# A change to a kernel

A Trainium2 kernel in Tile for eight cores. Each change is traced through the code before it is run; then its result is given, and at the end why.

## The inputs

From the reference program:

~~~python
D_MODEL = 1024
BATCH = 1
SEQ = 512
DEPTH = 1
NSA_HEADS = 16
NSA_KV_GROUPS = 4
NSA_Q_PER_GROUP = NSA_HEADS // NSA_KV_GROUPS
NSA_HEAD_DIM = 64
CMP_BLOCK = 32
CMP_STRIDE = 16
CMP_HIDDEN = 4 * NSA_HEAD_DIM
SEL_BLOCK = 64
SEL_TOPK = 8
WINDOW = 512
Q_BLOCK = 64
SSM_D_INNER = 2 * D_MODEL
SSM_HEAD_DIM = 64
SSM_HEADS = SSM_D_INNER // SSM_HEAD_DIM
SSM_GROUPS = 4
SSM_STATE = 128
SSM_CONV = 4
SSM_CHUNK = 128
FFN_HIDDEN = 2816
FFN_CONV = 3
Q_W = NSA_HEADS * NSA_HEAD_DIM
KV_W = NSA_KV_GROUPS * NSA_HEAD_DIM
NSA_GATE_W = 3 * NSA_HEADS
SSM_BC_W = SSM_GROUPS * SSM_STATE
SSM_XBC_W = SSM_D_INNER + 2 * SSM_BC_W
IN_SIZES = (Q_W, KV_W, KV_W, KV_W, KV_W, KV_W, KV_W, NSA_GATE_W, SSM_D_INNER, SSM_XBC_W, SSM_HEADS, D_MODEL, D_MODEL)
IN_W = Q_W + 6 * KV_W + NSA_GATE_W + SSM_D_INNER + SSM_XBC_W + SSM_HEADS + 2 * D_MODEL
EPS = 1e-6
NEG_INF = -1e30
kernel_name = 'hybrid_nsa_ssd_convglu_block'
~~~

The reference program's inputs, by name, type and shape, before any split over the cores:

~~~text
x: bfloat16 [1, 512, 1024]
norm1_w: bfloat16 [1, 1024]
w_in: bfloat16 [1, 1024, 9808]
nsa_q_gain: bfloat16 [1, 64]
nsa_k_gain: bfloat16 [1, 3, 64]
cmp_pe_k: bfloat16 [1, 32, 64]
cmp_pe_v: bfloat16 [1, 32, 64]
cmp_wk1: bfloat16 [1, 2048, 256]
cmp_wk2: bfloat16 [1, 256, 64]
cmp_wv1: bfloat16 [1, 2048, 256]
cmp_wv2: bfloat16 [1, 256, 64]
ssm_conv_w: bfloat16 [1, 4, 3072]
ssm_conv_b: bfloat16 [1, 3072]
ssm_dt_bias: bfloat16 [1, 32]
ssm_a_log: bfloat16 [1, 32]
ssm_d: bfloat16 [1, 32]
ssm_norm_w: bfloat16 [1, 2048]
w_proj_a: bfloat16 [1, 1024, 1024]
w_proj_b: bfloat16 [1, 2048, 1024]
w_out: bfloat16 [1, 1024, 1024]
norm2_w: bfloat16 [1, 1024]
ffn_w_up: bfloat16 [1, 1024, 5632]
ffn_conv_w: bfloat16 [1, 3, 5632]
ffn_conv_b: bfloat16 [1, 5632]
ffn_w_down: bfloat16 [1, 2816, 1024]
~~~

## The kernel

This version passes the check below. Parts that the changes do not touch are left out, as marked.

~~~python
import numpy as np
import ml_dtypes
import concourse.bass as bass
from concourse import mybir
from concourse.kernels.custom_comms.mesh import tile_mesh_allgather_device, tile_mesh_alltoall_device
BF = mybir.dt.bfloat16
F32 = mybir.dt.float32
AF = mybir.ActivationFunctionType
ALU = mybir.AluOpType
AX = mybir.AxisListType
NEG = -1e30
EPS = 1e-6
def input_shard_spec():
    return {}
def _consts():
    bf = ml_dtypes.bfloat16
    i = np.arange(128)
    ident = np.eye(128)
    m1 = np.where(i[None, :] > i[:, None], NEG, 0.0)
    tgt = (i[:, None] > i[None, :]).astype(float)
    tle = (i[:, None] <= i[None, :]).astype(float)
    ones = np.ones((128, 128))
    bd = (i[:, None] // 64 == i[None, :] // 64).astype(float)
# ... lines 24 to 50 left out
def kernel(tc, ins, outs):
# ... lines 52 to 54 left out
    sy = nc.sync
    V, A, PE, PL = nc.vector, nc.scalar, nc.tensor, nc.gpsimd
    SET_LN = "natural_log_exp_and_others"
# ... lines 58 to 63 left out
    w_in = ins["w_in"][0]
    gates = {}
    def gated(key, out, in_):
        d = sy.dma_start(out=out, in_=in_)
        gates.setdefault(key, []).append(d)
    def open_gate(key, inst):
        for d in gates[key]:
            tc.add_manual_dep(d.ins, inst.ins.name, mybir.DependencyInfo(mybir.DependencyClass.Sync, mybir.DependencyReason.DATA))
    g_kc, g_b, g_a = "kc", "b", "a"
    def a2a(dst, src):
        tile_mesh_alltoall_device(tc, dst, src, "R p S f -> S p R f", replica_groups=G8)
# ... lines 75 to 81 stand in the diff
        pe2 = e2.enter_context(tc.tile_pool(name="e2", bufs=1, side="right", reuse_waits="tile"))
        wk = e2.enter_context(tc.tile_pool(name="wk", bufs=2, side="right", reuse_waits="tile"))
        psA = st.enter_context(tc.tile_pool(name="psA", bufs=6, space=bass.MemoryType.PSUM))
        psB = st.enter_context(tc.tile_pool(name="psB", bufs=2, space=bass.MemoryType.PSUM))
        def T(shape, dt, name):
            return sb.tile(shape, dt, name=name)
        def T1(shape, dt, name):
            return pe1.tile(shape, dt, name=name)
        def T2(shape, dt, name):
            return pe2.tile(shape, dt, name=name)
        def bank(pool=psA, tag="bk"):
            return pool.tile([128, 512], F32, name="bk", tag=tag)
        xt = T1([128, 4, 1024], BF, "xt")
        xs_ap = ins["x"][0].rearrange("(t p) d -> p t d", p=128)
        cb = T([128, 7 * 128], BF, "cb")
        A.dma_start(out=cb[:, 0:128], in_=bigd[:, 0:128])
        for t in range(4):
            (sy if t % 2 else A).dma_start(out=xt[:, t, :], in_=xs_ap[:, t, :])
        ident, m1, tgt, tle, ones, bd, cm1 = [cb[:, 128 * i:128 * i + 128] for i in range(7)]
        PM = T([128, 128], BF, "PM")
        PL.memset(PM[:], 0.0)
        R = {"n1w": 0, "kg": 8, "qg": 9, "pe": 10}
        PC = T([5, 512], BF, "PC")
        sy.dma_start(out=PM[0:8, :], in_=ins["norm1_w"][0].rearrange("(k p) -> k p", p=128))
        psp = sy.partition_id()
        par = psp & 1
        grp2 = psp & 6
        def wload(name, segs, eng=sy):
            n = sum(s[1] for s in segs)
            w = T1([128, 8, n], BF, name)
            o = 0
            for off, c in segs:
                eng.dma_start(out=w[:, :, o:o + c],
                              in_=w_in[:, bass.ds(off, c)].rearrange("(k p) c -> p k c", p=128))
                o += c
# ... lines 117 to 138 stand in the diff
            sy.dma_start(out=dtb[:, 4 * i:4 * i + 4], in_=ins[nm][0:1, bass.ds(psp * 4, 4)].broadcast_to([128, 4]))
        sy.dma_start(out=PM[8:9, :], in_=ins["nsa_k_gain"][0:1, 1:3, :].rearrange("a b d -> a (b d)"))
        for h in range(2):
# ... lines 142 to 148 stand in the diff
        QT1 = T2([96, 2, 512], BF, "QT1")
        QT2 = T2([96, 2, 512], BF, "QT2")
        sy.dma_start(out=QT1[64:96, :, :], in_=slqd[bass.ds(psp, 1), :, :, :].rearrange("a r h q -> r (a h) q"))
        slab = T([128, 2, 32], BF, "slab")
        sy.dma_start(out=slab[:].rearrange("p a b -> p (a b)"), in_=slad[bass.ds(psp, 1), :].broadcast_to([128, 64]))
        cm2 = T([32, 512], BF, "cm2")
# ... lines 155 to 160 stand in the diff
        sy.dma_start(out=PM2[0:8, :], in_=ins["norm2_w"][0].rearrange("(k p) -> k p", p=128))
        sy.dma_start(out=PM2[8:10, :], in_=ins["ssm_norm_w"][0, bass.ds(psp * 256, 256)].rearrange("(i p) -> i p", p=128))
        FW = (128, 128, 96)
        for gv in range(2):
            for i in range(3):
                sy.dma_start(out=PM2[12 + 9 * gv + 3 * i:15 + 9 * gv + 3 * i, 0:FW[i]],
                             in_=ins["ffn_conv_w"][0, :, bass.ds(psp * 352 + 2816 * gv + 128 * i, FW[i])])
            sy.dma_start(out=PM2[30 + 3 * gv:32 + 3 * gv, :],
                         in_=ins["ffn_conv_b"][0, bass.ds(psp * 352 + 2816 * gv, 256)].rearrange("(i p) -> i p", p=128))
            sy.dma_start(out=PM2[32 + 3 * gv:33 + 3 * gv, 0:96],
# ... lines 171 to 177 stand in the diff
        epsb = T([128, 1], F32, "epsb")
        PL.memset(epsb[:], EPS)
        onf = T([128, 128], F32, "onf")
        PL.memset(onf[:], 1.0)
        idf = T([128, 128], F32, "idf")
        V.tensor_copy(idf[:], ident)
        PMT = T([128, 128], F32, "PMT")
        PCT = T([128, 4, 8], F32, "PCT")
        hT = T1([128, 8, 512], BF, "hT")
        def tp(dst, src, n, cols=128):
            b = bank()
            bb = b[:, 0:64].bitcast(BF)[0:cols, 0:n]
            PE.transpose(bb, src, ident[0:n, 0:n])
            V.tensor_copy(dst, bb)
        def pc(name, i=0, n=1):
            return PMT[:, R[name] + i:R[name] + i + n]
        tp(PMT[:, 0:8], PM[0:8, :], 8)
        xb = [bank() for _ in range(4)]
        xv = [b[:].bitcast(BF).rearrange("p (k q) -> p k q", k=2) for b in xb]
# ... lines 197 to 207 stand in the diff
        dg1 = T1([128, 4, 128], F32, "dg1")
        b = bank()
        for t in range(4):
            V.tensor_scalar(dg1[:, t, :], idf[:], rs[:, t:t + 1], None, ALU.mult)
            PE.matmul(b[:, 128 * t:128 * t + 128], onf[:], dg1[:, t, :], start=True, stop=True)
        rb = T1([128, 512], F32, "rb")
# ... lines 214 to 220 stand in the diff
                V.scalar_tensor_tensor(hT[:, k, :], xv[k // 2][:, k % 2, :], pc("n1w", k), rb[:], ALU.mult, ALU.mult)
        def proj(w, c0, n=128):
            b = bank()
            for k in range(8):
                PE.matmul(b[0:n, :], w[:, k, c0:c0 + n], hT[:, k, :], start=k == 0, stop=k == 7)
            return b
        dgs = T1([128, 16, 128], BF, "dgs")
        for i in range(4):
# ... lines 229 to 235 stand in the diff
        wsrc = [(wxs, 0), (wxs, 128), (wB, 0), (wC, 0)]
        def conv(i):
            b2 = bank()
# ... lines 239 to 294 stand in the diff
        for t in range(4):
            b = bank()
            for k in range(8):
# ... lines 298 to 308 stand in the diff
        adt = T([128, 4, 4], F32, "adt")
        ah = T([128, 2, 16], BF, "ah")
        ahf = T([128, 2, 16], F32, "ahf")
        aneg = T([128, 4], F32, "aneg")
        dtbf = T([128, 12], F32, "dtbf")
        V.tensor_copy(dtbf[:], dtb[:])
# ... lines 315 to 325 stand in the diff
        V.tensor_copy(ah[:, 0, :], adf)
# ... lines 327 to 401 stand in the diff
        def ssd_state(c):
            b = bank()
            PE.matmul(b[:, 0:256], Bt[:, c, :], xdd[:, c].rearrange("p h d -> p (h d)"), start=True, stop=True)
            if c == 0:
                V.tensor_copy(prev[:, 1, :], b[:, 0:256])
            else:
                pt = wk.tile([128, 256], F32, name="pt", tag="pt")
                PL.tensor_tensor(pt[:].rearrange("p (h d) -> p h d", h=4), prev[:, c, :].rearrange("p (h d) -> p h d", h=4),
                                 ed[:, 2, c, :].unsqueeze(2).broadcast_to([128, 4, 64]), ALU.mult)
                V.tensor_tensor(prev[:, c + 1, :], pt[:], b[:, 0:256], ALU.add)
            PL.tensor_copy(prb[:, c + 1, :], prev[:, c + 1, :])
        mts = []
        def ssd_a(c):
            cs = slice(128 * c, 128 * c + 128)
            sg = wk.tile([128, 2, 4, 128], BF, name="sg", tag="sg")
            PL.tensor_tensor(sg[:, 0], tle.unsqueeze(1).broadcast_to([128, 4, 128]),
                             ah[:, 0, 4 * c:4 * c + 4].unsqueeze(2).broadcast_to([128, 4, 128]), ALU.mult)
            for h in range(4):
                V.tensor_scalar(sg[:, 1, h, :], tle, ahf[:, 1, 4 * c + h:4 * c + h + 1], None, ALU.mult)
            b2 = bank()
            PE.matmul(b2[:, 0:128], xT[:, 2, cs], xT[:, 3, cs], start=True, stop=True)
            cbm = wk.tile([128, 128], BF, name="cbm", tag="cbm")
            V.tensor_tensor(cbm[:], b2[:, 0:128], tle, ALU.mult)
            b = bank()
            for q in (1, 0):
                PE.matmul(b[:], tgt, sg[:, q].rearrange("p h l -> p (h l)"), start=q == 1, stop=q == 0)
            dc = wk.tile([128, 4, 128], BF, name="dc", tag="dc")
            A.activation(dc[:].rearrange("p h l -> p (h l)"), b[:], AF.Exp)
            mt = wk.tile([128, 4, 128], BF, name="mt", tag="mt")
            V.tensor_tensor(mt[:], dc[:], cbm[:].unsqueeze(1).broadcast_to([128, 4, 128]), ALU.mult)
            mts.append(mt)
        def ssd_b(c):
            cs = slice(128 * c, 128 * c + 128)
            mt = mts[c]
            b3 = bank()
            for h in range(4):
                PE.matmul(b3[:, 64 * h:64 * h + 64], mt[:, h, :], xd[:, c, h, :], start=True, stop=True)
            yc = wk.tile([128, 256], BF, name="yc", tag="yc")
            if c:
                PE.matmul(b3[:, 256:512], xT[:, 3, cs], prb[:, c, :], start=True, stop=True)
                yo = wk.tile([128, 256], F32, name="yo", tag="yo")
                V.tensor_tensor(yo[:].rearrange("p (h d) -> p h d", h=4), b3[:, 256:512].rearrange("p (h d) -> p h d", h=4),
                                ed[:, 0, c, :].unsqueeze(2).broadcast_to([128, 4, 64]), ALU.mult)
                V.tensor_tensor(yc[:], yo[:], b3[:, 0:256], ALU.add)
            else:
                V.tensor_copy(yc[:], b3[:, 0:256])
            b4 = bank()
            bv = b4[:, 0:128].bitcast(BF).rearrange("p (i l) -> p i l", i=2)
            for i in range(2):
# ... lines 451 to 456 stand in the diff
        kss = T([32, 2], F32, "kss")
        kcn = T([32, 64], BF, "kcn")
        def att_kc():
            open_gate(g_kc, V.tensor_copy(kcv[:], kcr[:, bass.ds(pdv & 6, 2), :]))
            V.tensor_copy(Vc[:, 0:64], kcv[:, 1, :])
            V.scalar_tensor_tensor(kcn[:], kcv[:, 0, :], 1.0, kcv[:, 0, :], ALU.mult, ALU.mult, accum_out=kss[:, 0:1])
            V.tensor_scalar(kss[:, 1:2], kss[:, 0:1], 1.0 / 64, EPS, ALU.mult, ALU.add)
            PL.tensor_tensor(kss[:, 1:2], kss[:, 1:2], mh[0:32, 0:1], ALU.pow)
            V.scalar_tensor_tensor(kcn[:], kcv[:, 0, :], kss[:, 1:2], kcg[:], ALU.mult, ALU.mult)
            b = bank()
            PE.transpose(b[0:64, 0:16].bitcast(BF), kcn[:], ident[0:32, 0:32])
            V.tensor_copy(KT[2][0:64, :], b[0:64, 0:16].bitcast(BF))
        KO = (0, 512, 896, 1152)
        AUG = T2([128, 4, 2, 32], BF, "AUG")
        PL.tensor_copy(AUG[:], slab[:].unsqueeze(1).broadcast_to([128, 4, 2, 32]))
        PT = T2([128, 4, 1280], BF, "PT")
        PTc = T2([32, 2, 512], BF, "PTc")
# ... lines 474 to 482 left out
        def att_p1(h, br):
            for t in range(4):
                b = bank()
                PE.matmul(b[:, 0:128 * t + 128], QT1[0:67, h, 128 * t:128 * t + 128], KT[br][0:67, 0:128 * t + 128], start=True, stop=False)
                PE.matmul(b[:, 128 * t:128 * t + 128], ident, m1, start=False, stop=True)
                V.tensor_reduce(AUG[:, t, h, 3 + br:4 + br], b[:, 0:128 * t + 128], AX.X, ALU.max, negate=True)
        def att_aug(h):
            b = bank()
            bv = b[64:96, 0:256].bitcast(BF)
            for t in range(4):
                PE.transpose(bv[:, 128 * t:128 * t + 128], AUG[:, t, h, :], ident)
            V.tensor_copy(QT2[64:96, h, :], bv)
        def att_p2(h, br):
            for kt in range(4):
                w = 512 - 128 * kt
                b = bank()
                PE.matmul(b[:, 0:w], KT[br][0:70, 128 * kt:128 * kt + 128], QT2[0:70, h, 128 * kt:512], start=True, stop=False)
                PE.matmul(b[:, 0:128], m1, ident, start=False, stop=True)
                A.activation(PT[:, 2 * h + br, KO[kt]:KO[kt] + w], b[:, 0:w], AF.Exp)
        def att_p2c(h):
            b = bank()
            PE.matmul(b[0:32, :], KT[2][0:70, :], QT2[0:70, h, :], start=True, stop=False)
            PE.matmul(b[0:32, :], ident[0:32, 0:32], cm2[:], start=False, stop=True)
            A.activation(PTc[:, h, :], b[0:32, :], AF.Exp)
        sna = T2([128, 8, 64], BF, "sna")
# ... lines 508 to 514 stand in the diff
                for br in range(2):
                    o = b[:, 65 * (3 * h + 1 + br):65 * (3 * h + 1 + br) + 65]
                    for kt in range(t + 1):
                        PE.matmul(o, PT[:, 2 * h + br, KO[kt] + 128 * (t - kt):KO[kt] + 128 * (t - kt) + 128], Vt[:, kt, br, :], start=kt == 0, stop=kt == t)
            ov = b[:, 0:390].rearrange("p (i d) -> p i d", i=6)
            rc = wk.tile([128, 6], F32, name="rc", tag="rc")
            V.reciprocal(rc[:], ov[:, :, 64])
            V.tensor_tensor(rc[:], rc[:], gsg[:, t, :], ALU.mult)
            if t == 0:
                V.tensor_scalar(rc[:, 0:6:3], rc[:, 0:6:3], vis0[:], None, ALU.mult)
            tm = wk.tile([128, 6, 64], F32, name="tm", tag="tm")
            V.tensor_tensor(tm[:], ov[:, :, 0:64], rc[:].unsqueeze(2).broadcast_to([128, 6, 64]), ALU.mult)
            tv = tm[:].rearrange("p (h r) d -> p h r d", h=2)
            ya = wk.tile([128, 2, 64], BF, name="ya", tag="ya")
            y2 = wk.tile([128, 2, 64], F32, name="y2", tag="y2")
            PL.tensor_tensor(y2[:], tv[:, :, 0, :], tv[:, :, 1, :], ALU.add)
            PL.tensor_tensor(ya[:], y2[:], tv[:, :, 2, :], ALU.add)
            b = bank()
# ... lines 533 to 556 stand in the diff
        snb = T2([128, 8, 3, 64], BF, "snb")
        b = bank(psB, "ov")
        for i in range(2):
            PL.tensor_tensor(yz[:, i, :], ysb[:, i, :], zs[:, i, :], ALU.mult) if i else V.tensor_tensor(yz[:, i, :], ysb[:, i, :], zs[:, i, :], ALU.mult)
            A.activation(yq[:, i, :], yz[:, i, :], AF.Square)
            PE.matmul(b[:], ones, yq[:, i, :], start=i == 0, stop=i == 1)
            V.tensor_scalar(snb[:, :, 1 + i - 1, :], yz[:, i, :].rearrange("p (s f) -> p s f", s=8), pc2("snw", i), None, ALU.mult)
        A.copy(snb[:, :, 2, :], b[:].rearrange("p (s f) -> p s f", s=8))
        rcb = T([128, 8, 3, 64], BF, "rcb")
        a2a(rcb[:].rearrange("p r a f -> p r (a f)"), snb[:].rearrange("p r a f -> p r (a f)"))
        att_p1(1, 1)
        att_aug(1)
        att_p2(1, 0)
# ... lines 570 to 575 stand in the diff
        rcg = T([128, 1], BF, "rcg")
        a2a(rca[:], sna[:])
        e2.close()
        pf = st.enter_context(tc.tile_pool(name="pf", bufs=1, side="right", reuse_waits="tile"))
        def TF(shape, dt, name):
            return pf.tile(shape, dt, name=name)
        gt = TF([128, 16, 64], F32, "gt")
        gtf = gt[:].rearrange("p a f -> p (a f)")
# ... lines 584 to 591 stand in the diff
        for k in range(8):
            PE.transpose(bv[:, k, :], xo[:, 128 * k:128 * k + 128], ident[0:64, 0:64])
        V.tensor_copy(xTo[:], bv)
# ... lines 595 to 614 stand in the diff
        V.tensor_tensor(mb[:], bb_[:], gt[:, 8:16, :].rearrange("p a f -> p (a f)"), ALU.mult)
        ba = bank()
        for j in range(8):
            for k in range(8):
                PE.matmul(ba[:, 64 * j:64 * j + 64], wpa[:, k, 128 * j:128 * j + 128], rca[:, k, :], start=k == 0, stop=k == 7)
        open_gate(g_a, PL.tensor_copy(rcg[:], rca[:, 0, 0:1]))
        V.tensor_tensor(ma[:], ba[:], gt[:, 0:8, :].rearrange("p a f -> p (a f)"), ALU.mult)
        V.tensor_tensor(mg[:].rearrange("p a f -> p (a f)"), ma[:], mb[:], ALU.add)
        b = bank()
        for j in range(8):
            for k in range(8):
                PE.matmul(b[:, 64 * j:64 * j + 64], wo[:, k, 128 * j:128 * j + 128], mg[:, k, :], start=k == 0, stop=k == 7)
        x2 = TF([128, 8, 64], F32, "x2")
        x2f = x2[:].rearrange("p a f -> p (a f)")
        V.tensor_tensor(x2f, b[:], xTo[:].rearrange("p a f -> p (a f)"), ALU.add)
        x2q = TF([128, 8, 64], BF, "x2q")
        A.activation(x2q[:].rearrange("p a f -> p (a f)"), x2f, AF.Square)
        x2w = TF([128, 8, 64], F32, "x2w")
        V.tensor_tensor(x2w[:], x2[:], pc2("n2w", 0, 8).unsqueeze(2).broadcast_to([128, 8, 64]), ALU.mult)
        b = bank()
        for k in range(8):
            PE.matmul(b[:, 0:64], ones, x2q[:, k, :], start=k == 0, stop=k == 7)
# ... lines 637 to 643 stand in the diff
            V.tensor_tensor(h2[c][:], x2w[:, 4 * c:4 * c + 4, :], r2[:].unsqueeze(1).broadcast_to([128, 4, 64]), ALU.mult)
            ag(h2a[c][:].rearrange("p r k f -> p r (k f)"), h2[c][:].rearrange("p k f -> p (k f)"))
        x2b = TF([128, 2, 8, 64], BF, "x2b")
        V.tensor_copy(x2b[:, 0], x2[:])
        V.tensor_tensor(x2b[:, 1], x2[:], x2b[:, 0], ALU.subtract)
        fpre = TF([128, 6, 514], BF, "fpre")
        PL.memset(fpre[:, :, 0:2], 0.0)
        act = TF([128, 3, 512], BF, "act")
        ub = [bank() for _ in range(6)]
        for c in range(2):
            for n in range(6):
                i, gv = n // 2, n % 2
                w = FW[i]
                for k in range(4):
                    PE.matmul(ub[n][0:w, :].rearrange("p (r f) -> p r f", r=8), wu[:, 4 * c + k, gv, 128 * i:128 * i + w],
                              h2a[c][:, :, k, :], start=c == 0 and k == 0, stop=c == 1 and k == 3)
                if c == 1:
                    (A.copy if gv == 0 else V.tensor_copy)(fpre[0:w, n, 2:514], ub[n][0:w, :])
        for i in range(3):
            w = FW[i]
            cps = []
            for gv in range(2):
                b2 = bank(psB, "ov")
# ... lines 667 to 684 left out
        for c in range(2):
# ... lines 686 to 696 left out
            ov = outs[0][0].rearrange("(r p) c -> p r c", p=64)
# ... lines 698 to 700 left out
~~~

## The check

Each version is built for the chip and then run in the instruction-level simulator with its race detector on. The run must end, and the outputs must be finite and agree with the reference within bounds. A version can fail by a data race, a semaphore race, a deadlock, NaN or inf, wrong values, a read of memory that it has not written, or a refusal by the build. The simulator fills memory that was never written with NaN and refuses most reads of bytes that still belong to an earlier tile. Tile gives a tile its slot at its first write; tiles of one tag take their slots in the order in which the code first writes them, while other ready work may be reordered; a deadlock over slots is found when the kernel is built. The race detector takes semaphore waits and drains, with what follows from them, as order. Queue order serves between TensorE's matmuls and transposes, except in the row-tile case below; on another engine it does not order a compute instruction's write after an earlier compute instruction's read, whatever the distance. It also counts as data races, when nothing orders them, two engines on one PSUM bank and 32-partition quadrant, reads included; two matmuls from different row tiles of one tiling mode into one bank and quadrant; and two Pool instructions in which different Q7 cores both read or both write the same 16 partitions, the cores being counted from each operand's start partition. A wait on an engine's compute instruction covers its earlier compute instructions. Most reads of SBUF or PSUM bytes last written under another tensor's name are refused, padding included.

## Change 1, to the kernel above

~~~diff
--- before.py
+++ after.py
@@ -75,7 +75,9 @@
     def ag(dst, src):
         tile_mesh_allgather_device(tc, dst, src, "R p f -> S p R f", replica_groups=G8)
     with ExitStack() as st:
-        st.enter_context(tc.manual_schedule(engines={mybir.EngineType.Activation}))
+        kp = tc.keep_in_program_order
+        def pre_table(name):
+            kp(A.preload_act_table_set(name))
         sb = st.enter_context(tc.tile_pool(name="sb", bufs=1, side="left"))
         e1, e2 = ExitStack(), ExitStack()
         pe1 = e1.enter_context(tc.tile_pool(name="e1", bufs=1, side="left", reuse_waits="tile"))
@@ -117,22 +119,14 @@
             return w
         wxs = wload("wxs", [(psp * 256 + 4656, 256)])
         A.dma_start(out=cb[:, 128:896], in_=bigd[:, 128:896])
-        wkc = wload("wkc", [(par * 256 + grp2 * 32 + 1024, 64)])
         cwv, cbv = ins["ssm_conv_w"][0], ins["ssm_conv_b"]
         for src, r, n in ((cwv, 0, 4), (cbv, 4, 1)):
             sy.dma_start(out=PC[r:r + n, 0:256], in_=src[:, bass.ds(psp * 256, 256)])
             sy.dma_start(out=PC[r:r + n, 256:512].rearrange("r (a c) -> r a c", a=2),
                          in_=src[:, 2048:3072].rearrange("r (a c) -> r a c", a=2)[:, :, bass.ds(grp2 * 64, 128)])
-        w1 = T1([128, 16, 256], BF, "w1")
-        w2 = T1([128, 2, 64], BF, "w2")
-        for cnd, a, b in ((par == 0, "cmp_wk1", "cmp_wk2"), (par == 1, "cmp_wv1", "cmp_wv2")):
-            sy.dma_start(out=w1[:], in_=ins[a][0].rearrange("(j p) c -> p j c", p=128), cond=cnd)
-            sy.dma_start(out=w2[:], in_=ins[b][0].rearrange("(j p) c -> p j c", p=128), cond=cnd)
-        sy.dma_start(out=PM[10:26, :], in_=ins["cmp_pe_k"][0].rearrange("(j u) d -> j (u d)", u=2), cond=par == 0)
-        sy.dma_start(out=PM[10:26, :], in_=ins["cmp_pe_v"][0].rearrange("(j u) d -> j (u d)", u=2), cond=par == 1)
         wB = wload("wB", [(grp2 * 64 + 6704, 128)])
         wC = wload("wC", [(grp2 * 64 + 7216, 128)])
-        wg = wload("wg", [(psp * 256 + 7760, 256)])
+        wz = wload("wz", [(psp * 256 + 2608, 256)])
         wv = wload("wv", [(grp2 * 32 + 1792, 64), (grp2 * 32 + 2304, 64), (psp * 6 + 2560, 6), (psp * 4 + 7728, 4)])
         dtb = T([128, 12], BF, "dtb")
         for i, nm in enumerate(("ssm_dt_bias", "ssm_a_log", "ssm_d")):
@@ -142,7 +136,14 @@
             sy.dma_start(out=PM[9:10, 64 * h:64 * h + 64], in_=ins["nsa_q_gain"][0:1, :])
         wkk = wload("wkk", [(grp2 * 32 + 1536, 64), (grp2 * 32 + 2048, 64)])
         wq = wload("wq", [(psp * 128, 128)])
-        wz = wload("wz", [(psp * 256 + 2608, 256)])
+        wkc = wload("wkc", [(par * 256 + grp2 * 32 + 1024, 64)])
+        w1 = T1([128, 16, 256], BF, "w1")
+        w2 = T1([128, 2, 64], BF, "w2")
+        for cnd, a, b in ((par == 0, "cmp_wk1", "cmp_wk2"), (par == 1, "cmp_wv1", "cmp_wv2")):
+            sy.dma_start(out=w1[:], in_=ins[a][0].rearrange("(j p) c -> p j c", p=128), cond=cnd)
+            sy.dma_start(out=w2[:], in_=ins[b][0].rearrange("(j p) c -> p j c", p=128), cond=cnd)
+        sy.dma_start(out=PM[10:26, :], in_=ins["cmp_pe_k"][0].rearrange("(j u) d -> j (u d)", u=2), cond=par == 0)
+        sy.dma_start(out=PM[10:26, :], in_=ins["cmp_pe_v"][0].rearrange("(j u) d -> j (u d)", u=2), cond=par == 1)
         KT = [T2([96, 512], BF, "KTs"), T2([96, 512], BF, "KTw"), T2([96, 32], BF, "KTc")]
         for i, (o, n) in enumerate(((0, 512), (512, 512), (1024, 32))):
             sy.dma_start(out=KT[i][64:96, :], in_=kaugd[:, o:o + n])
@@ -155,6 +156,9 @@
         sy.dma_start(out=cm2[:], in_=cm2d[:, :])
         kcg = T([32, 64], BF, "kcg")
         sy.dma_start(out=kcg[:], in_=ins["nsa_k_gain"][0:1, 0, :].broadcast_to([32, 64]))
+        wg = wload("wg", [(psp * 256 + 7760, 256)])
+        xo = T([64, 1024], BF, "xo")
+        sy.dma_start(out=xo[:], in_=ins["x"][0, bass.ds(psp * 64, 64), :])
         PM2 = T([128, 128], BF, "PM2")
         PL.memset(PM2[:], 0.0)
         R2 = {"n2w": 0, "snw": 8, "fw": 12, "fb": 30}
@@ -171,7 +175,7 @@
                          in_=ins["ffn_conv_b"][0:1, bass.ds(psp * 352 + 2816 * gv + 256, 96)])
         ppl = PL.partition_id()
         pdv = V.partition_id()
-        A.preload_act_table_set("silu_and_others")
+        pre_table("silu_and_others")
         ss = T([128, 4], F32, "ss")
         mh = T([128, 4], F32, "mh")
         PL.memset(mh[:], -0.5)
@@ -197,11 +201,11 @@
         for t in range(4):
             for k in range(8):
                 PE.transpose(xv[k // 2][:, k % 2, 128 * t:128 * t + 128], xt[:, t, 128 * k:128 * k + 128], ident)
-            jk = wk.tile([128, 1024], BF, name="jk", tag="jk")
+            jk = wk.tile([128, 512], F32, name="jk", tag="jk")
             if t % 2 == 0:
-                A.activation(jk[:], xt[:, t, :], AF.Square, accum_out=ss[:, t:t + 1])
+                A.activation(jk[:].bitcast(BF), xt[:, t, :], AF.Square, accum_out=ss[:, t:t + 1])
             else:
-                V.scalar_tensor_tensor(jk[:], xt[:, t, :], 1.0, xt[:, t, :], ALU.mult, ALU.mult, accum_out=ss[:, t:t + 1])
+                V.scalar_tensor_tensor(jk[:].bitcast(BF), xt[:, t, :], 1.0, xt[:, t, :], ALU.mult, ALU.mult, accum_out=ss[:, t:t + 1])
         rs = T([128, 4], F32, "rs")
         V.tensor_scalar(rs[:], ss[:], 1.0 / 1024, EPS, ALU.mult, ALU.add)
         PL.tensor_tensor(rs[:], rs[:], mh[:], ALU.pow)
@@ -214,7 +218,7 @@
         A.copy(rb[:], b[:])
         for k in range(8):
             if k % 3 == 2:
-                xw = wk.tile([128, 512], F32, name="xw", tag="xw")
+                xw = wk.tile([128, 512], F32, name="jk", tag="jk")
                 A.activation(xw[:], xv[k // 2][:, k % 2, :], AF.Copy, scale=pc("n1w", k))
                 PL.tensor_tensor(hT[:, k, :], xw[:], rb[:], ALU.mult)
             else:
@@ -229,7 +233,10 @@
             tp(PCT[:, i, 0:5], PC[:, 128 * i:128 * i + 128], 5)
         for i in range(4):
             for j in range(4):
-                V.tensor_scalar(dgs[:, 4 * i + j, :], ident, PCT[:, i, j:j + 1], None, ALU.mult)
+                if i == 1:
+                    A.activation(dgs[:, 4 * i + j, :], ident, AF.Copy, scale=PCT[:, i, j:j + 1])
+                else:
+                    (PL if i > 1 else V).tensor_scalar(dgs[:, 4 * i + j, :], ident, PCT[:, i, j:j + 1], None, ALU.mult)
         xT = T2([128, 4, 512], BF, "xT")
         pre = T1([128, 4, 515], BF, "pre")
         PL.memset(pre[:, :, 0:3], 0.0)
@@ -239,56 +246,18 @@
             for j in range(4):
                 PE.matmul(b2[:], dgs[:, 4 * i + j, :], pre[:, i, j:j + 512], start=j == 0, stop=j == 3)
             A.activation(xT[:, i, :], b2[:], AF.Silu, bias=PCT[:, i, 4:5])
-        X2 = T1([128, 16, 32], BF, "X2")
-        kcr = T([32, 8, 64], BF, "kcr")
-        def compress_in():
-            b = bank()
-            for u in range(2):
-                for k in range(8):
-                    PE.matmul(b[64 * u:64 * u + 64, 0:256], wkc[:, k, :], hT[:, k, u::2], start=k == 0, stop=k == 7)
-            bv = b[:, 0:256].rearrange("p (c j) -> p j c", j=8)
-            V.tensor_copy(X2[:, 0:8, 0:31], bv[:, :, 0:31])
-            V.tensor_copy(X2[:, 8:16, 0:31], bv[:, :, 1:32])
-        def compress_mlp():
-            b = bank()
-            bb = b[:, 0:64].bitcast(BF)
-            PE.transpose(bb, PM[:], ident)
-            V.tensor_copy(PMT[:, 8:26], bb[:, 8:26])
-            V.tensor_copy(X2[:, :, 31], pc("pe", 0, 16))
-            b = bank()
-            for hb in range(2):
-                for j in range(16):
-                    PE.matmul(b[:, 32 * hb:32 * hb + 32], w1[:, j, 128 * hb:128 * hb + 128], X2[:, j, :], start=j == 0, stop=j == 15)
-            hid = T([128, 2, 32], F32, "hid")
-            hie = T([128, 2, 32], F32, "hie")
-            hib = T([128, 2, 32], BF, "hib")
-            bv = b[:, 0:64].rearrange("p (a c) -> p a c", a=2)
-            hpe = T([128, 2], F32, "hpe")
-            V.tensor_copy(hpe[:], bv[:, :, 31])
-            V.tensor_tensor(hid[:], bv, hpe[:].unsqueeze(2).broadcast_to([128, 2, 32]), ALU.add)
-            A.activation(hib[:], hid[:], AF.Silu)
-            b = bank()
-            for hb in range(2):
-                PE.matmul(b[0:32, 0:64], hib[:, hb, :], w2[:, hb, :], start=hb == 0, stop=hb == 1)
-            kcs = T([32, 64], BF, "kcs")
-            V.tensor_copy(kcs[:], b[0:32, 0:64])
-            ag(kcr[:], kcs[:])
         for i in range(4):
             b = proj(*wsrc[i])
             (V.tensor_copy if i % 2 else A.copy)(pre[:, i, 3:515], b[:])
             if i:
                 conv(i - 1)
-            if i == 1:
-                compress_in()
-            if i == 3:
+        zs = T2([128, 2, 512], BF, "zs")
+        for i in range(2):
+            b = proj(wz, 128 * i)
+            A.activation(zs[:, i, :], b[:], AF.Silu)
+            if i == 0:
                 conv(3)
-                compress_mlp()
-        gs = T2([128, 8, 2, 64], BF, "gs")
-        for i in range(2):
-            b = proj(wg, 128 * i)
-            A.copy(gs[:, :, i, :], b[:].rearrange("p (s f) -> p s f", s=8))
-        gr = T([128, 8, 2, 64], BF, "gr")
-        a2a(gr[:].rearrange("p r a f -> p r (a f)"), gs[:].rearrange("p r a f -> p r (a f)"))
+        pre_table(SET_LN)
         Vt = T2([128, 4, 2, 65], BF, "Vt")
         PL.memset(Vt[:, :, :, 64:65], 1.0)
         gdt = T([128, 4, 10], F32, "gdt")
@@ -298,11 +267,6 @@
                 PE.matmul(b[:, 0:138], hT[:, k, 128 * t:128 * t + 128], wv[:, k, :], start=k == 0, stop=k == 7)
             V.tensor_copy(gdt[:, t, :], b[:, 128:138])
             A.copy(Vt[:, t, :, 0:64], b[:, 0:128].rearrange("p (a d) -> p a d", a=2))
-        zs = T2([128, 2, 512], BF, "zs")
-        for i in range(2):
-            b = proj(wz, 128 * i)
-            A.activation(zs[:, i, :], b[:], AF.Silu)
-        A.preload_act_table_set(SET_LN)
         dtx = T([128, 4, 4], F32, "dtx")
         dta = T([128, 4, 4], F32, "dta")
         dt = T([128, 4, 4], F32, "dt")
@@ -315,11 +279,11 @@
         sd = T([128, 2], F32, "sd")
         for hh in range(2):
             PL.tensor_copy(sd[64 * hh:64 * hh + 64, :], dtbf[64 * hh:64 * hh + 64, 8 + hh:12:2])
-        A.activation(aneg[:], dtbf[:, 4:8], AF.Exp)
+        kp(A.activation(aneg[:], dtbf[:, 4:8], AF.Exp))
         V.tensor_tensor(dtx[:], gdt[:, :, 6:10], dtbf[:, 0:4].unsqueeze(1).broadcast_to([128, 4, 4]), ALU.add)
-        A.activation(dta[:], dtx[:], AF.Abs)
+        kp(A.activation(dta[:], dtx[:], AF.Abs))
         A.activation(dta[:], dta[:], AF.Exp, scale=-1.0)
-        A.activation(dta[:], dta[:], AF.Ln, bias=1.0)
+        kp(A.activation(dta[:], dta[:], AF.Ln, bias=1.0))
         V.scalar_tensor_tensor(dt[:], dtx[:], 0.0, dta[:], ALU.max, ALU.add)
         V.scalar_tensor_tensor(adt[:], dt[:], -1.0, aneg[:].unsqueeze(1).broadcast_to([128, 4, 4]), ALU.mult, ALU.mult)
         adf = adt[:].rearrange("p a b -> p (a b)")
@@ -327,75 +291,9 @@
         V.tensor_tensor(ah[:, 1, :], adf, ah[:, 0, :], ALU.subtract)
         V.tensor_copy(ahf[:], ah[:])
         gsg = T([128, 4, 6], F32, "gsg")
-        A.activation(gsg[:], gdt[:, :, 0:6], AF.Exp, scale=-1.0)
+        kp(A.activation(gsg[:], gdt[:, :, 0:6], AF.Exp, scale=-1.0))
         V.tensor_scalar(gsg[:], gsg[:], 1.0, None, ALU.add)
         V.reciprocal(gsg[:], gsg[:])
-        qgs = T([128, 1], F32, "qgs")
-        V.tensor_scalar(qgs[:], pc("qg"), 0.125, None, ALU.mult)
-        qk = [proj(wkk, 0), proj(wq, 0)]
-        for b, gain, dsts in ((qk[0], pc("kg"), (KT[0][0:64, :], KT[1][0:64, :])),
-                              (qk[1], qgs[:], (QT1[0:64, 0, :], QT1[0:64, 1, :]))):
-            sq = wk.tile([128, 512], BF, name="sq", tag="sq")
-            A.activation(sq[:], b[:], AF.Square)
-            b2 = bank(psB, "ov")
-            PE.matmul(b2[:], bd, sq[:], start=True, stop=True)
-            ms = wk.tile([128, 512], F32, name="ms", tag="ms")
-            A.activation(ms[:], b2[:], AF.Ln, scale=1.0 / 64, bias=epsb[:])
-            A.activation(ms[:], ms[:], AF.Exp, scale=-0.5)
-            for h in range(2):
-                s = slice(64 * h, 64 * h + 64)
-                V.scalar_tensor_tensor(dsts[h], b[s, :], gain[s, :], ms[s, :], ALU.mult, ALU.mult)
-        for h in range(2):
-            PL.tensor_copy(QT2[0:64, h, :], QT1[0:64, h, :])
-        wpb = T([128, 16, 1024], BF, "wpb")
-        for c in range(8):
-            gated(g_kc, out=wpb[:, 2 * c:2 * c + 2, :],
-                         in_=ins["w_proj_b"][0, 256 * c:256 * c + 256, :].rearrange("(k p) c -> p k c", p=128))
-        wpa = T([128, 8, 1024], BF, "wpa")
-        for c in range(4):
-            gated(g_kc, out=wpa[:, 2 * c:2 * c + 2, :],
-                         in_=ins["w_proj_a"][0, 256 * c:256 * c + 256, :].rearrange("(k p) c -> p k c", p=128))
-        e1.close()
-        pl1 = st.enter_context(tc.tile_pool(name="l1", bufs=1, side="left", reuse_waits="tile"))
-        wo = pl1.tile([128, 8, 1024], BF, name="wo")
-        for c in range(4):
-            gated(g_b, out=wo[:, 2 * c:2 * c + 2, :],
-                         in_=ins["w_out"][0, 256 * c:256 * c + 256, :].rearrange("(k p) c -> p k c", p=128))
-        wu = pl1.tile([128, 8, 2, 352], BF, name="wu")
-        for c in range(2):
-            for gv in range(2):
-                gated(g_a, out=wu[:, 4 * c:4 * c + 4, gv, :],
-                             in_=ins["ffn_w_up"][0, 512 * c:512 * c + 512, bass.ds(psp * 352 + 2816 * gv, 352)].rearrange("(k p) c -> p k c", p=128))
-        wd = pl1.tile([128, 3, 1024], BF, name="wd")
-        for i in range(3):
-            gated(g_a, out=wd[0:FW[i], i, :], in_=ins["ffn_w_down"][0, bass.ds(psp * 352 + 128 * i, FW[i]), :])
-        PMT2 = T([128, 128], F32, "PMT2")
-        b = bank()
-        bb = b[:, 0:64].bitcast(BF)
-        PE.transpose(bb, PM2[:], ident)
-        V.tensor_copy(PMT2[:], bb)
-        def pc2(name, i=0, n=1):
-            return PMT2[:, R2[name] + i:R2[name] + i + n]
-        b = bank()
-        for i, m in enumerate((tle, tgt, ones)):
-            for q in range(2):
-                PE.matmul(b[:, 16 * i:16 * i + 16], m, ah[:, q, :], start=q == 0, stop=q == 1)
-        ed = T2([128, 3, 4, 4], F32, "ed")
-        A.activation(ed[:].rearrange("p a b c -> p (a b c)"), b[:, 0:48], AF.Exp)
-        xd = T2([128, 4, 4, 64], BF, "xd")
-        xdd = T2([128, 4, 4, 64], BF, "xdd")
-        Bt = T2([128, 3, 128], BF, "Bt")
-        for c in range(4):
-            cs = slice(128 * c, 128 * c + 128)
-            b = bank()
-            bv = b[:, 0:192].bitcast(BF)
-            for i in range(3 if c < 3 else 2):
-                PE.transpose(bv[:, 128 * i:128 * i + 128], xT[:, i, cs], ident)
-            V.tensor_tensor(xd[:, c], bv[:, 0:256].rearrange("p (h d) -> p h d", h=4),
-                            dt[:, c, :].unsqueeze(2).broadcast_to([128, 4, 64]), ALU.mult)
-            if c < 3:
-                A.copy(Bt[:, c, :], bv[:, 256:384])
-                PL.tensor_tensor(xdd[:, c], xd[:, c], ed[:, 1, c, :].unsqueeze(2).broadcast_to([128, 4, 64]), ALU.mult)
         prev = T2([128, 4, 256], F32, "prev")
         prb = T2([128, 4, 256], BF, "prb")
         ysb = T2([128, 2, 512], F32, "ysb")
@@ -451,6 +349,27 @@
                 PE.transpose(bv[:, i, :], yc[:, 128 * i:128 * i + 128], ident)
             for i in range(2):
                 V.scalar_tensor_tensor(ysb[:, i, cs], xT[:, i, cs], sd[:, i:i + 1], bv[:, i, :], ALU.mult, ALU.add)
+        b = bank()
+        bb = b[:, 0:64].bitcast(BF)
+        PE.transpose(bb, PM[:], ident)
+        V.tensor_copy(PMT[:, 8:26], bb[:, 8:26])
+        qgs = T([128, 1], F32, "qgs")
+        V.tensor_scalar(qgs[:], pc("qg"), 0.125, None, ALU.mult)
+        qk = [proj(wkk, 0), proj(wq, 0)]
+        for b, gain, dsts in ((qk[0], pc("kg"), (KT[0][0:64, :], KT[1][0:64, :])),
+                              (qk[1], qgs[:], (QT1[0:64, 0, :], QT1[0:64, 1, :]))):
+            sq = wk.tile([128, 512], BF, name="sq", tag="sq")
+            A.activation(sq[:], b[:], AF.Square)
+            b2 = bank(psB, "ov")
+            PE.matmul(b2[:], bd, sq[:], start=True, stop=True)
+            ms = wk.tile([128, 512], F32, name="ms", tag="ms")
+            kp(A.activation(ms[:], b2[:], AF.Ln, scale=1.0 / 64, bias=epsb[:]))
+            A.activation(ms[:], ms[:], AF.Exp, scale=-0.5)
+            for h in range(2):
+                s = slice(64 * h, 64 * h + 64)
+                V.scalar_tensor_tensor(dsts[h], b[s, :], gain[s, :], ms[s, :], ALU.mult, ALU.mult)
+        for h in range(2):
+            PL.tensor_copy(QT2[0:64, h, :], QT1[0:64, h, :])
         kcv = T([32, 2, 64], BF, "kcv")
         Vc = T([32, 65], BF, "Vc")
         PL.memset(Vc[:, 64:65], 1.0)
@@ -508,7 +427,7 @@
         vis0 = T([128, 1], F32, "vis0")
         V.tensor_scalar(vis0[:], cm1[:, 0:1], -1e29, None, ALU.is_gt)
         def att_pv(t):
-            b = bank(psB, "ov")
+            b = bank()
             for h in range(2):
                 o = b[:, 65 * (3 * h):65 * (3 * h) + 65]
                 PE.matmul(o, PTc[:, h, 128 * t:128 * t + 128], Vc[:], start=True, stop=True)
@@ -533,24 +452,114 @@
             bv = b[:, 0:64].bitcast(BF)
             PE.transpose(bv, ya[:].rearrange("p a b -> p (a b)"), ident)
             V.tensor_copy(sna[:, 2 * t:2 * t + 2, :], bv.rearrange("p (s f) -> p s f", s=2))
-        att_kc()
+        PMT2 = T([128, 128], F32, "PMT2")
+        b = bank()
+        bb = b[:, 0:64].bitcast(BF)
+        PE.transpose(bb, PM2[:], ident)
+        V.tensor_copy(PMT2[:], bb)
+        def pc2(name, i=0, n=1):
+            return PMT2[:, R2[name] + i:R2[name] + i + n]
+        b = bank()
+        for i, m in enumerate((tle, tgt, ones)):
+            for q in range(2):
+                PE.matmul(b[:, 16 * i:16 * i + 16], m, ah[:, q, :], start=q == 0, stop=q == 1)
+        ed = T2([128, 3, 4, 4], F32, "ed")
+        A.activation(ed[:].rearrange("p a b c -> p (a b c)"), b[:, 0:48], AF.Exp)
+        xd = T2([128, 4, 4, 64], BF, "xd")
+        xdd = T2([128, 4, 4, 64], BF, "xdd")
+        Bt = T2([128, 3, 128], BF, "Bt")
+        for c in range(4):
+            cs = slice(128 * c, 128 * c + 128)
+            b = bank()
+            bv = b[:, 0:192].bitcast(BF)
+            for i in range(3 if c < 3 else 2):
+                PE.transpose(bv[:, 128 * i:128 * i + 128], xT[:, i, cs], ident)
+            V.tensor_tensor(xd[:, c], bv[:, 0:256].rearrange("p (h d) -> p h d", h=4),
+                            dt[:, c, :].unsqueeze(2).broadcast_to([128, 4, 64]), ALU.mult)
+            if c < 3:
+                A.copy(Bt[:, c, :], bv[:, 256:384])
+                PL.tensor_tensor(xdd[:, c], xd[:, c], ed[:, 1, c, :].unsqueeze(2).broadcast_to([128, 4, 64]), ALU.mult)
+        X2 = T1([128, 16, 32], BF, "X2")
+        kcr = T([32, 8, 64], BF, "kcr")
+        def compress_in():
+            b = bank()
+            for u in range(2):
+                for k in range(8):
+                    PE.matmul(b[64 * u:64 * u + 64, 0:256], wkc[:, k, :], hT[:, k, u::2], start=k == 0, stop=k == 7)
+            bv = b[:, 0:256].rearrange("p (c j) -> p j c", j=8)
+            V.tensor_copy(X2[:, 0:8, 0:31], bv[:, :, 0:31])
+            V.tensor_copy(X2[:, 8:16, 0:31], bv[:, :, 1:32])
+        def compress_mlp():
+            V.tensor_copy(X2[:, :, 31], pc("pe", 0, 16))
+            b = bank()
+            for hb in range(2):
+                for j in range(16):
+                    PE.matmul(b[:, 32 * hb:32 * hb + 32], w1[:, j, 128 * hb:128 * hb + 128], X2[:, j, :], start=j == 0, stop=j == 15)
+            hid = T([128, 2, 32], F32, "hid")
+            hie = T([128, 2, 32], F32, "hie")
+            hib = T([128, 2, 32], BF, "hib")
+            bv = b[:, 0:64].rearrange("p (a c) -> p a c", a=2)
+            hpe = T([128, 2], F32, "hpe")
+            V.tensor_copy(hpe[:], bv[:, :, 31])
+            V.tensor_tensor(hid[:], bv, hpe[:].unsqueeze(2).broadcast_to([128, 2, 32]), ALU.add)
+            A.activation(hie[:], hid[:], AF.Exp, scale=-1.0)
+            A.activation(hie[:], hie[:], AF.Ln, bias=1.0)
+            A.activation(hie[:], hie[:], AF.Exp, scale=-1.0)
+            V.tensor_tensor(hib[:], hid[:], hie[:], ALU.mult)
+            b = bank()
+            for hb in range(2):
+                PE.matmul(b[0:32, 0:64], hib[:, hb, :], w2[:, hb, :], start=hb == 0, stop=hb == 1)
+            kcs = T([32, 64], BF, "kcs")
+            V.tensor_copy(kcs[:], b[0:32, 0:64])
+            ag(kcr[:], kcs[:])
         ssd_state(0)
         ssd_a(0)
         ssd_state(1)
+        ssd_state(2)
+        compress_in()
+        compress_mlp()
+        att_p1(0, 0)
         ssd_a(1)
-        att_p1(0, 0)
-        ssd_state(2)
         ssd_b(0)
         att_p1(0, 1)
+        gs = T2([128, 8, 2, 64], BF, "gs")
+        for i in range(2):
+            b = proj(wg, 128 * i)
+            A.copy(gs[:, :, i, :], b[:].rearrange("p (s f) -> p s f", s=8))
+        gr = T([128, 8, 2, 64], BF, "gr")
+        a2a(gr[:].rearrange("p r a f -> p r (a f)"), gs[:].rearrange("p r a f -> p r (a f)"))
+        wpb = T([128, 16, 1024], BF, "wpb")
+        for c in range(8):
+            gated(g_kc, out=wpb[:, 2 * c:2 * c + 2, :],
+                         in_=ins["w_proj_b"][0, 256 * c:256 * c + 256, :].rearrange("(k p) c -> p k c", p=128))
+        wpa = T([128, 8, 1024], BF, "wpa")
+        for c in range(4):
+            gated(g_kc, out=wpa[:, 2 * c:2 * c + 2, :],
+                         in_=ins["w_proj_a"][0, 256 * c:256 * c + 256, :].rearrange("(k p) c -> p k c", p=128))
+        e1.close()
+        pl1 = st.enter_context(tc.tile_pool(name="l1", bufs=1, side="left", reuse_waits="tile"))
+        wo = pl1.tile([128, 8, 1024], BF, name="wo")
+        for c in range(4):
+            gated(g_b, out=wo[:, 2 * c:2 * c + 2, :],
+                         in_=ins["w_out"][0, 256 * c:256 * c + 256, :].rearrange("(k p) c -> p k c", p=128))
+        wu = pl1.tile([128, 8, 2, 352], BF, name="wu")
+        for c in range(2):
+            for gv in range(2):
+                gated(g_a, out=wu[:, 4 * c:4 * c + 4, gv, :],
+                             in_=ins["ffn_w_up"][0, 512 * c:512 * c + 512, bass.ds(psp * 352 + 2816 * gv, 352)].rearrange("(k p) c -> p k c", p=128))
+        wd = pl1.tile([128, 3, 1024], BF, name="wd")
+        for i in range(3):
+            gated(g_a, out=wd[0:FW[i], i, :], in_=ins["ffn_w_down"][0, bass.ds(psp * 352 + 128 * i, FW[i]), :])
+        ssd_a(2)
         ssd_b(1)
-        ssd_a(2)
+        att_kc()
         att_p1c()
         att_aug(0)
+        att_p2(0, 0)
         ssd_a(3)
-        att_p2(0, 0)
         ssd_b(2)
+        att_p2(0, 1)
         att_p1(1, 0)
-        att_p2(0, 1)
         ssd_b(3)
         yz = ysb
         yq = T2([128, 2, 512], BF, "yq")
@@ -570,6 +579,20 @@
         att_p2(1, 1)
         att_p2c(0)
         att_p2c(1)
+        sq4 = T([128, 4, 64], F32, "sq4")
+        rv = rcb[:, :, 2, :].rearrange("p (g u) f -> p g u f", u=2)
+        open_gate(g_b, V.tensor_tensor(sq4[:], rv[:, :, 0, :], rv[:, :, 1, :], ALU.add))
+        A.activation(sq4[:], sq4[:], AF.Ln, scale=1.0 / 512, bias=epsb[:])
+        A.activation(sq4[:], sq4[:], AF.Exp, scale=-0.5)
+        yn = T([128, 8, 2, 64], BF, "yn")
+        for u in range(2):
+            V.tensor_tensor(yn[:].rearrange("p (g u) i f -> p g u i f", u=2)[:, :, u],
+                            rcb[:].rearrange("p (g u) i f -> p g u i f", u=2)[:, :, u, 0:2, :],
+                            sq4[:].unsqueeze(2).broadcast_to([128, 4, 2, 64]), ALU.mult)
+        bb_ = bank(psB, "ov")
+        for j in range(8):
+            for k in range(16):
+                PE.matmul(bb_[:, 64 * j:64 * j + 64], wpb[:, k, 128 * j:128 * j + 128], yn[:, k // 2, k % 2, :], start=k == 0, stop=k == 15)
         for t in range(4):
             att_pv(t)
         rca = T([128, 8, 64], BF, "rca")
@@ -584,8 +607,6 @@
         A.activation(gtf, gr[:].rearrange("p r a f -> p (r a f)"), AF.Exp, scale=-1.0)
         A.activation(gtf, gtf, AF.Ln, bias=1.0)
         A.activation(gtf, gtf, AF.Exp, scale=-1.0)
-        xo = TF([64, 1024], BF, "xo")
-        gated(g_b, xo[:], ins["x"][0, bass.ds(psp * 64, 64), :])
         xTo = TF([128, 8, 64], F32, "xTo")
         b = bank()
         bv = b[:, 0:256].bitcast(BF).rearrange("p (k q) -> p k q", k=8)
@@ -595,20 +616,6 @@
         fdg = TF([128, 18, 128], BF, "fdg")
         for i in range(18):
             V.tensor_scalar(fdg[:, i, :], ident, pc2("fw", i), None, ALU.mult)
-        sq4 = TF([128, 4, 64], F32, "sq4")
-        rv = rcb[:, :, 2, :].rearrange("p (g u) f -> p g u f", u=2)
-        open_gate(g_b, V.tensor_tensor(sq4[:], rv[:, :, 0, :], rv[:, :, 1, :], ALU.add))
-        A.activation(sq4[:], sq4[:], AF.Ln, scale=1.0 / 512, bias=epsb[:])
-        A.activation(sq4[:], sq4[:], AF.Exp, scale=-0.5)
-        yn = TF([128, 8, 2, 64], BF, "yn")
-        for u in range(2):
-            V.tensor_tensor(yn[:].rearrange("p (g u) i f -> p g u i f", u=2)[:, :, u],
-                            rcb[:].rearrange("p (g u) i f -> p g u i f", u=2)[:, :, u, 0:2, :],
-                            sq4[:].unsqueeze(2).broadcast_to([128, 4, 2, 64]), ALU.mult)
-        bb_ = bank()
-        for j in range(8):
-            for k in range(16):
-                PE.matmul(bb_[:, 64 * j:64 * j + 64], wpb[:, k, 128 * j:128 * j + 128], yn[:, k // 2, k % 2, :], start=k == 0, stop=k == 15)
         ma = TF([128, 512], F32, "ma")
         mb = TF([128, 512], F32, "mb")
         mg = TF([128, 8, 64], BF, "mg")
@@ -637,7 +644,7 @@
         r2 = TF([128, 64], F32, "r2")
         A.activation(r2[:], b[:, 0:64], AF.Ln, scale=1.0 / 1024, bias=epsb[:])
         A.activation(r2[:], r2[:], AF.Exp, scale=-0.5)
-        A.preload_act_table_set("silu_and_others")
+        pre_table("silu_and_others")
         h2 = [TF([128, 4, 64], BF, f"h2{c}") for c in range(2)]
         h2a = [TF([128, 8, 4, 64], BF, f"h2a{c}") for c in range(2)]
         for c in range(2):
~~~

### Trace

1. Hunks in order:
   - Manual scheduling of Activation goes; `kp` and `pre_table` come.
   - Loads of `wkc`, `w1`, `w2`, the PM rows 10:26, `wz` and `wg` change place; `xo` moves from `pf` to `sb`, ungated.
   - `jk` becomes [128,512] F32 seen as bf16, and `xw` joins tag "jk".
   - `dgs` is spread over V, A and PL.
   - `compress_*`, the gate projection, q/k, weights, PMT2 and `ed`/`xd`/`Bt` move down, `zs` up; the hidden SiLU becomes Exp/Ln/Exp and a product.
   - `att_pv` takes psA; call order changes.
   - `sq4`, `yn`, `bb_` move before `att_pv`, `bb_` into psB and the tiles into `sb`.

2. Does keeping only some Activation instructions in order create a cycle? The `kp` sequence is the first preload, SET_LN preload, `aneg`, Abs, Ln(`dta`), `gsg`, two Ln(`ms`), last preload. Dependencies run forward: `dta` needs `dtx`, which needs `gdt`; `ms` needs the banks of `proj(wkk,0)` and `proj(wq,0)`. None needs a later member. Unpinned activations are ordered at least by their data. A Silu placed after the SET_LN preload would need its own load; the Trainium skill on activation tables says a back-end pass puts a load before each activation that needs one. No cycle appears.

3. Tag "jk", 2 slots of 2048 bytes. First writes: jk0 (A), jk1 (V), jk2 (A), jk3 (V), xw at k=2, xw at k=5. From jk2 on, each waits only until an earlier tile of the tag is done with its slot. Each jk is scratch with no reader. The view `bitcast(BF)` has 1024 elements, equal to `xt[:, t, :]`. `xw` is written entirely by A before PL reads it under its own name. Closed by `A.activation(xw[:], ...)` standing ahead of the PL product.

4. `dgs`: i=0 on V, i=1 on A, i=2,3 on PL. `ident` and `PCT` are in SBUF, so PL is legal. PL operands all start at partition 0, so each core stays on its own 16 partitions. `conv(i)` reads `dgs[:, 4*i+j]` after the writers, a tracked dependency.

5. Is every moved name written before its read? `PE.transpose(bb, PM[:], ident)` now precedes `qgs`; PM was memset whole and rows 8, 9, 10:26 are loaded before it, so `pc("qg")`, `pc("kg")` and `pc("pe", 0, 16)` read PMT columns 8 to 25 just written. `ssd_state` closes over `ed`, `xdd`, `Bt`; they are bound before `ssd_state(0)`. `att_kc` reads `kcr`, written by `ag` in `compress_mlp()`, called earlier. `att_p1c()` follows `att_kc()`, which writes `KT[2][0:64]`; its body is left out, but its place after `att_kc` and before `att_aug(0)` holds. X2 columns 0:31 come from `compress_in`, column 31 from `compress_mlp`. `pc2` is bound before `snb`.

6. SSD loop. `prev[1]` from state 0, `prev[2]` from 1, `prev[3]` from 2; `ssd_b(1)`, (2), (3) read `prb[1..3]`, all written earlier. Tag "mt" has 2 slots: a(0), a(1), b(0), a(2), b(1), a(3), b(2), b(3). mt2 takes mt0's slot after `ssd_b(0)`; mt3 takes mt1's after `ssd_b(1)`. A slot cycle on this tag would need at least an `ssd_a` in front of the `ssd_b` that frees its slot, which the list does not have.

7. PSUM: 6 psA and 2 psB banks. `qk` holds two psA and uses psB for `b2`. `att_pv(t)` holds one psA for `ov` and takes another for the transpose. `bb_` holds one psB slot until `mb`; the other psB slot is free, and between them nothing else asks for psB. `xb` holds four psA while `rb` takes a fifth. Later `ub` wants six psA, and all earlier banks have readers that come before. No starvation.

8. Gates. `wpb` and `wpa` wait for the `kcv` copy, which needs `kcr`. Could they sit in front of what opens them? `ag(kcr)` and `a2a(gr)` stand before the gated DMAs in code. `att_kc` follows all of them, so `gates["kc"]` is filled. `wo` waits for the `sq4` add, which needs `rcb`; that needs `snb`, hence ssd and the first attention, and none of these reads `wo`. `wu` and `wd` wait for `rca`, after `att_pv`. `bb_` needs `wpb`, gated by kc only, and `yn`. No circle. Collective order stays kcr, gr, rcb, rca, h2a.

9. Pool closing. `e1.close()` comes after `proj(wg, ...)` and `compress_mlp()`, the last uses of `hT`, `w1`, `X2`. `wo` overlays e1 with tile-wise waits. `yn`, `sq4`, `xo` live in `sb`, so `e2.close()` does not touch them.

10. Space, in bytes per partition, tiles rounded to 32. `sb`: 70688, including `wpb` 32768, `wpa` 16384, `rcb` 3072 and the new `xo` 2048, `sq4` 1024, `yn` 2048. `e1`: 61888. `e2`: 49696. `wk`: 14368 × 2 = 28736. Sum 211008. The Trainium skill gives about 208 KiB usable, leaving about 1,800. Growth over the old version is 5120 − 4096 = 1024. Tiles in lines 474 to 482 are unseen, so the margin is narrow but the printed sum fits.

11. Values. `hie` = exp(−ln(1+exp(−x))) is the sigmoid, and `hib` = x·sigmoid(x), the same SiLU; it overflows only for x below about −88, far from a hidden unit of this size. `hid` stays F32 and `hie` is written before each read. `xo` is plain input, complete before its transposes by the tracked DMA.

12. Weighing: no certain fault is found. The riskiest new access is `bb_` held in psB across `att_pv` and `e2.close()`; it closes because `att_pv` now takes `b = bank()` from psA. What remains is the narrow space margin and the builder's handling of `kp`. A pass is the forecast.

Verdict before the run: it passes the check (chance of passing: 80 in 100).

### Result

The version passed the check.

## Why change 1 passed

A near version read memory that it had not written, or went out of bounds:

~~~text
concourse.bass_interp.WorkerFailure: Worker process crashed during simulation: 1 (exit code 1), 2 (exit code 1), 3 (exit code 1), 4 (exit code 1), 5 (exit code 1), 8 (exit code 1)
Worker 1 raised RuntimeError: Attempt to read data for sbuf tensor PMT_212 (id: 37) accessed memory that's uninitialized
(The other workers' errors are in this exception's `raised`, and on stderr.)
~~~

From that version to this one:

~~~diff
--- before.py
+++ after.py
@@ -350,4 +350,8 @@
             for i in range(2):
                 V.scalar_tensor_tensor(ysb[:, i, cs], xT[:, i, cs], sd[:, i:i + 1], bv[:, i, :], ALU.mult, ALU.add)
+        b = bank()
+        bb = b[:, 0:64].bitcast(BF)
+        PE.transpose(bb, PM[:], ident)
+        V.tensor_copy(PMT[:, 8:26], bb[:, 8:26])
         qgs = T([128, 1], F32, "qgs")
         V.tensor_scalar(qgs[:], pc("qg"), 0.125, None, ALU.mult)
@@ -487,8 +491,4 @@
             V.tensor_copy(X2[:, 8:16, 0:31], bv[:, :, 1:32])
         def compress_mlp():
-            b = bank()
-            bb = b[:, 0:64].bitcast(BF)
-            PE.transpose(bb, PM[:], ident)
-            V.tensor_copy(PMT[:, 8:26], bb[:, 8:26])
             V.tensor_copy(X2[:, :, 31], pc("pe", 0, 16))
             b = bank()
~~~

The change moves the q/k block away from the compression. `qgs` reads `pc("qg")`, PMT column 9, and the key gain reads `pc("kg")`, column 8. Before that block the printed code writes only columns 0 to 7: `tp(PMT[:, 0:8], PM[0:8, :], 8)`.

In the passing version before the change, `compress_mlp()` was called in the projection loop, ahead of `qgs`, and its `V.tensor_copy(PMT[:, 8:26], bb[:, 8:26])` filled both columns. Now `compress_mlp()` runs only after `ssd_state(2)`, long after `qgs`.

The line that keeps this right is the same copy, now standing directly before `qgs` with its own `PE.transpose(bb, PM[:], ident)`. It also serves `pc("pe", 0, 16)`, columns 10 to 25, later.

The near version left transpose and copy inside `compress_mlp`. Its message, an uninitialized read of `PMT_212`, fits that. The first such read in code order is that of `qgs`; the message does not name the instruction.

The rule comes from the code and the message: a dependency tracker can order a read only behind a write that stands earlier in the code, and the simulator refuses most reads of bytes never written.

On a chip. No chip run of this version is shown, and a pass in the simulator leaves that open.

The trace in hindsight. The forecast was right. Step 5 decided it: it found that the PM transpose "now precedes `qgs`" and that columns 8 to 25 are "just written". The last step ranked `bb_` as the riskiest access instead, though the near failure lay at PMT.

One link of step 8 is false: `snb` is made from `ysb`, `zs` and `PMT2`, so it needs the SSD part but no result of the first attention; the conclusion that no circle exists still holds. Recounted: tag "jk" has six first writes over 2 slots; step 10 gives 70688 + 61888 + 49696 + 28736 = 211008, leaving about 1,800 of about 208 KiB.

The result settles the doubts on the space margin and on the builder's handling of `kp`, as far as the build and simulator go. Step 5 on `att_p1c()` and step 10 on tiles in left-out lines rested on unseen code.

To carry over. When a block that reads some columns of a shared tile is moved or its helper is called later, list which earlier line writes exactly those columns; a helper's hidden write, as in `compress_mlp`, must still come before the first read.
